# A change to a kernel

A Trainium2 kernel in raw Bass. Each change is traced through the code before it is run; then its result is given, and at the end why.

## The inputs

From the reference program:

~~~python
D_MODEL = 1024
BATCH = 1
SEQ = 512
DEPTH = 2
GRID_W = 64
CTX_LEN = 256
Q_BLOCK = 128
WINDOW = 128
ROPE_BASE = 10000.0
EPS = 1e-6
NEG_INF = -1e30
MLA_HEADS = 8
MLA_NOPE = 64
MLA_ROPE = 32
MLA_V = 64
MLA_Q_RANK = 256
MLA_KV_RANK = 256
GQA_HEADS = 8
GQA_KV_HEADS = 2
GQA_DIM = 64
WIN_HEADS = 8
WIN_KV_HEADS = 2
WIN_DIM = 64
CONV_CH = 512
CONV_K = 3
AB_MIX = MLA_HEADS * MLA_V + GQA_HEADS * GQA_DIM
AB_SPLIT = (MLA_Q_RANK, MLA_KV_RANK, MLA_ROPE,
            GQA_HEADS * GQA_DIM, GQA_KV_HEADS * GQA_DIM, GQA_KV_HEADS * GQA_DIM,
            AB_MIX)
AB_IN = sum(AB_SPLIT)
CD_MIX = WIN_HEADS * WIN_DIM + CONV_CH
CD_SPLIT = (WIN_HEADS * WIN_DIM, WIN_KV_HEADS * WIN_DIM, WIN_KV_HEADS * WIN_DIM,
            CONV_CH, CONV_CH, CONV_CH, CD_MIX)
CD_IN = sum(CD_SPLIT)
PLE_DIM = 256
HEAD_DIM = 128
MIX_WIDTH = D_MODEL
N_HEADS_A = MIX_WIDTH // (2 * HEAD_DIM)
A_QK_DIM = HEAD_DIM // 2
A_V_DIM = HEAD_DIM
N_HEADS_B = MIX_WIDTH // (2 * HEAD_DIM)
QBLK = 128
def setup_inputs(seed=0):
    out = dict(first_inputs(seed))
    for name, value in second_inputs(seed + 1).items():
        if name != "x":
            out[name + "_2"] = value
    return out
def setup_inputs(seed=0):
    import zlib
    import numpy as np
    out = dict(_drawn_inputs(seed))
    spreads = {}
    factors = {'mla_cq_gain': 8.0,
     'mla_ckv_gain': 3.149,
     'mla_q_gain': 8.0,
     'mla_k_gain': 8.0,
     'gqa_q_gain': 8.0,
     'gqa_k_gain': 8.0,
     'win_q_gain': 8.0,
     'win_k_gain': 8.0,
     'win_sink': 8.0,
     'norm_g_2': 5.91,
     'b_forget_2': 8.0,
     'qn_a_2': 8.0,
     'kn_a_2': 8.0,
     'qn_b_2': 8.0,
     'kn_b_2': 8.0,
     'lam_q1_2': 8.0,
     'lam_k1_2': 8.0,
     'lam_q2_2': 2.894,
     'subln_g_2': 8.0,
     'qn_c_2': 8.0,
     'kn_c_2': 8.0}
    for name, (base, spread) in spreads.items():
        noise = np.random.default_rng([zlib.crc32(name.encode()), seed]).standard_normal(out[name].shape)
        drawn = base * np.exp(spread * noise) if base else spread * noise
        out[name] = jnp.asarray(drawn.astype(out[name].dtype))
    for name, factor in factors.items():
        out[name] = (out[name] * factor).astype(out[name].dtype)
    return out
~~~

## The kernel

This version passes the check below. Parts that the changes do not touch are left out, as marked.

~~~python
import math
from contextlib import ExitStack
import numpy as np
import concourse.bass as bass
from concourse import mybir
F32 = mybir.dt.float32
F32R = mybir.dt.float32r
I32 = mybir.dt.int32
ACT = mybir.ActivationFunctionType
ALU = mybir.AluOpType
AX = mybir.AxisListType
P = 128
D = 1024
KT = D // P
NX, NC = 4, 2
NT = NX + NC
XT = list(range(NX))
CT = list(range(NX, NT))
ALL = XT + CT
CW = 512
RAW, SPL = 3, 2
# ... lines 22 to 54 left out
    sel = np.zeros((P, 2))
# ... lines 56 to 60 left out
        self.chunks, self.units, self.splits = [], [], 0
    def chunk(self, name, w, tiles, lhs, evac, split=True, form="row", kts=KT, slabs=2, order=None):
# ... lines 63 to 71 left out
def build(nc, io, out, known):
# ... lines 73 to 79 left out
    def to(name, key, by=1):
        s = sem(name)
        counts[name] += by
        assert (name, key) not in noted, (name, key)
        noted[name, key] = counts[name]
        return s, by
    def at(name, key):
        if known is None:
            return sem(name), 1
        return sem(name), known[name, key]
    with ctx:
# ... lines 91 to 107 left out
        mod_b = sb("mod_b", [P, 2, 24])
        modc = sb("modc", [P, 2, 24, 2])
# ... lines 110 to 116 left out
        sel = sb("sel", [P, 2])
        silu_pad = sb("silu_pad", [P, KT, 32])
# ... lines 119 to 125 left out
        ssq = sb("ssq", [P, 96])
        rstd = sb("rstd", [P, 64])
        heads_rstd = sb("heads_rstd", [P, 96])
        row_ssq = sb("row_ssq", [P, 2, 8])
        row_rstd = sb("row_rstd", [P, 8])
        newton = sb("newton", [P, 96])
        nmax = sb("nmax", [P, 4])
        rsum = sb("rsum", [P, 4])
        rinv = sb("rinv", [P, 16])
# ... lines 135 to 141 left out
        rx = sb("rx", [P, NT, D])
        rz = sb("rz", [P, NT, D])
        gate = sb("gate", [P, 2, D])
        squares = sb("squares", [P, 768])
        lamv = squares[:, 64:320].rearrange("p (a n) -> p a n", a=4)
        mod_b_rows, cvec, silu_tmp = squares[0:48, 384:512], squares[0:16, 512:640], squares[0:16, 640:768]
        hTh, hTl, h2h, buf4, h2l, buf5, cTh, cTl, mla_q, k_twice, kTg, qTl, kTl, more_q, _, k_beside, kTw, both, _, both_low = same_place(
            [("hTh", [P, KT, NT * P], F32R), ("hTl", [P, KT, NT * P], F32R)],
            [("h2h", [P, KT, CW], F32R), ("buf4", [P, NX, CW], F32), ("h2l", [P, KT, CW], F32R), ("buf5", [P, NX, CW], F32)],
            [("cTh", [P, 4, NT * P], F32R), ("cTl", [P, 4, NT * P], F32R), ("mla_q", [P, NT, 768], F32),
             ("k_twice", [P, NT, 2 * P], F32)],
            [("kTg", [P, 2, NT * P], F32R), ("qTl", [P, 2, NT * P], F32R), ("kTl", [P, 2, NT * P], F32R), ("more_q", [P, 2, NT * P], F32R)],
# ... lines 154 to 159 left out
        qTh, kTh, pr1, prT1, qT2, kT2, pr2, prT2, fk, every, qTs, kTs, mod_w_even, whi_third, wlo_third, win_qT, win_kT, win_pr, win_prT = same_place(
            [("qTh", [P, 2, NT * P], F32R), ("kTh", [P, 2, NT * P], F32R)] + [(n_, [P, 2, NT * P], F32) for n_ in ("pr1", "prT1")],
            [(n_, [P, 2, NX * P], F32) for n_ in ("qT2", "kT2", "pr2", "prT2")] + [("fk", [P, 2, CW], F32R), ("every", [P, P], F32R)],
            [(n_, [P, 2, NT * P], F32R) for n_ in ("qTs", "kTs")],
            [("mod_w_even", [P, KT, CW], F32)],
            [("whi_third", [P, 2, CW], F32R), ("wlo_third", [P, 2, CW], F32R)],
            [("win_qT", [P, 4, CW], F32R), ("win_kT", [P, 2, NT * P], F32R), ("win_pr", [P, 2, 5 * P + 1], F32), ("win_prT", [P, 5 * P], F32)])
        cq, gq, kr, buf0, buf1, buf2, pTh, pTl, mod_w_odd, _, kTh_more, qTh_more, kTl_more = same_place(
            [("cq", [P, NT, CW], F32), ("gq", [P, NT, 768], F32), ("kr", [P, NT, 32], F32)],
            [("buf0", [P, NX, CW], F32), ("buf1", [P, NX, CW], F32), ("buf2", [P, NX, CW], F32)],
            [("pTh", [P, 2, CW], F32R), ("pTl", [P, 2, CW], F32R)],
            [("mod_w_odd", [P, KT, CW], F32)],
            [("mla_values", [P, NT, CW], F32)] + [(n_, [P, 2, NT * P], F32R) for n_ in ("kTh_more", "qTh_more", "kTl_more")])
        mla_k = rx[:, :, :].rearrange("p t n -> p (t n)")[:, 0:NT * 768].rearrange("p (t n) -> p t n", t=NT)
# ... lines 174 to 180 left out
        rx_tail = rx[:, :, :].rearrange("p t n -> p (t n)")[:, NT * 768:NT * D]
        cq_tail = cq[:, :, :].rearrange("p t n -> p (t n)")[:, NX * CW:NX * CW + 768]
        psum = ctx.enter_context(nc.psum_tensor("psum", [P, 8, 512], F32))
# ... lines 184 to 201 left out
        def gain(name):
            a, b = gain_at[name]
            return gains[:, a:b]
# ... lines 205 to 212 left out
        def stage(name, items):
            ST[name] = [plan.chunk(f"{name}{i}" if len(items) < 10 else f"{name}_{i}", *it[0], **it[1]) for i, it in enumerate(items)]
# ... lines 215 to 225 stand in the diff
            return (w, tiles, lhs, evac), k
        stage("in1", [proj(win1[:, a:b], ALL, "hT", ("act", (a, b))) for a, b in ((0, 512), (512, 1024), (1024, 1312))]
# ... lines 228 to 260 left out
                    first_bank += len(c["tiles"])
# ... lines 262 to 331 left out
        def groups_of(name, k0, k1, tiles=None):
# ... lines 333 to 349 left out
        COLUMNS = ("gqa", "mla", "win")
        def units_of(name):
            if name in COLUMNS:
                return [(h, t) for h0 in range(0, 8, 2) for t in ((0, 4, 1, 5, 2, 3) if name != "win" else XT) for h in (h0, h0 + 1)]
            if name == "diff":
                return [(h, t) for h in range(4) for t in ((3, 0, 2, 1) if h < 3 else (3, 2, 1, 0))]
            return [(h, t) for h in range(4 if name == "fox" else 8) for t in (3, 0, 2, 1)]
# ... lines 357 to 380 left out
        DK = dict(gqa=64, mla=96, win=64, diff=128, fox=128, odd=128)
# ... lines 382 to 429 left out
        def low_place(kind, h):
            first, second = (qTl, more_q) if kind == "q" else (kTl, kTl_more)
            return (first if h % 4 < 2 else second)[:, h % 2, :]
        def probs(name, j):
            if j % 3 == 2:
                return cq_tail if name == "win" else rx_tail[:, 0:768]
            return (win_pr if name == "win" else pr1)[:, j % 3, :]
        def turned_probs(name, j):
            if name == "win":
                return (win_prT[:, :], gains[:, 0:768], gate[:, 1, 256:D])[j % 3]
            return prT1[:, j % 3, :] if j % 3 < 2 else rx_tail[:, 768:1536]
        def gate_columns(name, m):
            h, t = units_of(name)[2 * m]
            k = h // 2 + (4 if name == "gqa" else 0)
            return (win_zT if name == "win" else zT)[:, k, t * P:(t + 1) * P]
        MIXED = {("mla", p_): p_ for p_ in range(4)} | {("gqa", p_): 4 + p_ for p_ in range(4)} | {("win", p_): p_ for p_ in range(4)}
        def mixed_columns(name, p_):
            k = MIXED[name, p_]
# ... lines 448 to 453 stand in the diff
                  ("mla", 44): ("mla", 2), ("mla", 48): ("gqa", 2), ("mla", 49): ("gqa", 3), ("mla", 51): ("mla", 3),
# ... lines 455 to 497 left out
                    for tiles in ([XT, CT] if wide or name == "win" else [XT]):
# ... lines 499 to 509 left out
        def prep_times(name):
            at_, preps = {}, preps_of(name)
            nxt = 0
            for p_ in preps:
                need = p_[1]
                if need == 0 or need == 1 and name in COLUMNS:
                    at_.setdefault(-1, []).append(p_)
                    continue
                heads = [h for h, _ in units_of(name)]
                h = heads[need]
                g = GROUP[name] if p_[0][0] == "k" else 1
                first = next(j for j, a in enumerate(heads) if a // g == h // g - 1)
                if name in COLUMNS:
                    first = next(j for j, a in enumerate(heads) if a // 2 == h // 2 - 1)
                    before = sum(q_[1] // 12 == need // 12 for q_ in preps[:preps.index(p_)])
                    when = first + (3 * before // 2 if name == "mla" else 2 + 2 * before)
                    if name == "win":
                        when = max(nxt, first + 1)
                else:
                    when = max(nxt, first)
                when = min(when, need - 1)
                at_.setdefault(when, []).append(p_)
                nxt = when + (2 if name in STACKED else 1)
            return at_
        def parts_of(name, p_):
            key, _, _, tiles, dst, d = p_
# ... lines 536 to 567 left out
        def prep_bank(name, p_):
            first = [q_[0] for q_ in prep_times(name)[-1]]
            if p_[0] not in first or name not in BEFORE:
                return 7
            return (7, 6)[first.index(p_[0]) % 2]
        def cols_of(name, t):
# ... lines 574 to 579 stand in the diff
            "cq": (lambda t: heads_view(cq[:, t, 0:256], 1), 1, 256, "mla_cq_gain", ALL, None),
            "ckv": (lambda t: heads_view(cq[:, t, 256:512], 1), 1, 256, "mla_ckv_gain", ALL, None),
            "mq": (lambda t: heads_view(mla_q[:, t, :], 8), 8, 96, "mla_q_gain", ALL, "grid32"),
# ... lines 583 to 612 left out
        def evac_of(cname, t):
            kind = CHUNK_OF[cname]["evac"][1]
            if kind[:3] in ("res", "ple") and not sums_on_gpsimd(cname[:-1], t, int(kind[-1])):
                return summed(cname[:-1], t, int(kind[-1]))
            return ("evac_" + CHUNK_OF[cname]["evac"][0], (cname, t))
# ... lines 618 to 650 left out
        def norm_ready(name, t):
            by = {"gk": ["in12"], "gq": ["in11", "in12"], "cq": ["in10"], "ckv": ["in10"], "mq": ["up0", "up1"], "mk": ["up2", "up3"],
                  "wk": ["in21"], "wq": ["in20"], "qa": ["in30"], "ka": ["in31"], "qb": ["in32"], "kb": ["in33"],
                  "q0": ["in40"], "q1": ["in41"], "k0": ["in42"], "k1": ["in43"], "sub": []}[name]
            return [evac_of(n_, t) for n_ in by] + ([("kr_copied", t)] if name == "mk" else [])
        block = ctx.enter_context(nc.Block())
        @block.sync
        def _(eng):
# ... lines 659 to 710 left out
            first_two = [u for n_ in ("in1", "up") for c in ST[n_] for u in c["units"]]
            for m, u in enumerate(first_two[4:], 4):
                weights(u)
# ... lines 714 to 720 stand in the diff
                    load(mod_tile(n_), io["mod_w"][i][:, k * P:(k + 1) * P].rearrange("(k p) n -> p k n", p=P), f"load_mod{n_ % 4}", n_)
            for u in ahead_of("out1"):
                weights(u)
            eng.wait_ge(*at("heads_turned", ("mla", preps_of("mla")[-1][0])))
# ... lines 725 to 728 left out
            eng.wait_ge(*at("product_v", ("mla", len(units_of("mla")) // 2 - 1)))
# ... lines 730 to 763 left out
        def _(eng):
            reader = {}
            def bank_free(b):
                if b in reader:
                    eng.wait_ge(*at(*reader[b]))
# ... lines 769 to 782 left out
                u, t = c["units"][0], c["tiles"][n_]
# ... lines 784 to 820 left out
                    groups, n_tiles = groups_beside(i), len(c["tiles"])
                    for n_, t in enumerate(c["tiles"]):
# ... lines 823 to 882 left out
            def beside_first(i, n_):
                turns = [("h1", k, g) for item in turns_at.get(("in1", 0, i), []) for k, g in groups_of(*item)]
                if i == 0:
                    places, at_tile = {0: turns[0:1], 1: turns[1:2], 3: turns[2:3], 4: turns[3:4], 5: turns[4:]}, 1
                else:
                    places, at_tile = {2: turns[0:1], 3: turns[1:2], 4: turns[2:3], 5: turns[3:4]}, 0
# ... lines 889 to 891 left out
                    first_modulation(i + 1)
                if i < 3 and n_ == at_tile + 1:
# ... lines 894 to 910 stand in the diff
                for k in range(4):
                    col = modc[:, i, 16 + 4 * j + k, s:s + 1].broadcast_to([P, P])
                    mm = eng.matmul(psum[:, 7, k * P:(k + 1) * P], col, ident[:, :], start=True, stop=True)
                mm.then_inc(*to("spread", (i, s, j)))
                reader[7] = ("spread_copied", (i, s, j))
            def keep_clock(n_):
                bank_free(6)
                for _ in range(n_):
                    mm = eng.transpose(psum[:, 6, 0:P], ident[:, :], ident[:, :])
                kept[0] += 1
                mm.then_inc(*to("clock_kept", kept[0]))
            kept = [0]
            def running_sums():
# ... lines 924 to 928 left out
                mm = eng.matmul(psum[:, 7, 16:32], ones, gates, start=True, stop=True)
                mm.then_inc(*to("cumsum", 0))
# ... lines 931 to 937 stand in the diff
                "odd": [("vector", ("normed", n_, t)) for n_ in ("k0", "q0") for t in XT]}
            values_of = {"diff": ("in37",), "fox": ("in38", "in34"), "odd": ("in46", "in47")}
            def prep(name, p_):
                key, _, rows, tiles, _, d = p_
                if p_[0] == prep_times(name)[-1][0][0]:
                    for w_ in ready_of[name]:
                        eng.wait_ge(*at(*w_))
# ... lines 945 to 950 stand in the diff
                    mm = eng.transpose(psum[0:m_, b, n_ * P:(n_ + 1) * P], rows(t), ident[:, :])
                mm.then_inc(*to("heads_turned", (name, key)))
                reader[b] = copied(name, p_)
            def wait_heads(name, j, waited):
                for p_ in preps_of(name):
                    if p_[1] <= j and p_[0] not in waited:
                        waited.add(p_[0])
                        eng.wait_ge(*at(*copied(name, p_)))
            def turn_probs(name, i, place):
                nb = len(blocks_of(name, units_of(name)[i][1]))
                eng.wait_ge(*at("exps", (name, i)))
                nb0 = first_blocks(name, units_of(name)[i][1])
                for b0, b1, bk in ((0, nb0, 4), (nb0, nb, 5))[::-1 if name in COLUMNS else 1]:
                    if b0 >= nb:
                        continue
                    bank_free(bk)
                    for b in range(b0, b1):
                        mm = eng.transpose(psum[:, bk, (b - b0) * P:(b - b0 + 1) * P], place[:, b * P:(b + 1) * P], ident[:, :])
                    mm.then_inc(*to("probs_turned", (name, i, int(b0 > 0))))
                    reader[bk] = ("probs_a" if b0 == 0 else "probs_b", (name, i))
            def copies_ready(name, i):
# ... lines 972 to 984 stand in the diff
                            reader[b] = ("exps", (name, j))
# ... lines 986 to 994 left out
                        for a, b, c0 in spans:
                            dst = psum_flat[:, s0 * 512 + c0:s0 * 512 + c0 + b - a]
                            if name in STACKED:
                                eng.matmul(shaped(dst, ks(a, b)), q_, ks(a, b), start=True, stop=False)
                                mm = eng.matmul(shaped(dst, kl(a, b)), q_, kl(a, b), start=False, stop=True)
                            else:
                                eng.matmul(dst, q_, ks(a, b), start=True, stop=False)
                                eng.matmul(dst, q_, low_place("k", h)[0:DK[name], a:b], start=False, stop=False)
                                mm = eng.matmul(dst, low_place("q", h)[0:DK[name], t * P:(t + 1) * P], ks(a, b), start=False, stop=True)
                        mm.then_inc(*to("scores", (name, j)))
                    for what in preps_at(name, j):
                        prep(*what)
                    if j in KEEP.get(name, {}):
# ... lines 1008 to 1018 stand in the diff
                        bl = blocks_of(name, t)
                        for n_, b in enumerate(bl):
# ... lines 1021 to 1023 left out
                        eng.wait_ge(*at("vector", ("inverse", name, m)))
                        for e in range(2):
                            col = rinv[:, 2 * (m % 4) + e:2 * (m % 4) + e + 1].broadcast_to([P, 64])
# ... lines 1027 to 1032 stand in the diff
                qT, kT, pr, prT = temps(name)
                units, preps = units_of(name), prep_times(name)
                dk, dv = DK[name], DV[name]
                n_units, waited = len(units), set()
                for n_ in values_of[name]:
                    for t in XT:
                        eng.wait_ge(*at(*evac_of(n_, t)))
                for j in range(n_units + LAG + 1):
                    if j < n_units:
                        h, t = units[j]
                        wait_heads(name, j, waited)
# ... lines 1044 to 1070 left out
            def pair_attention():
# ... lines 1072 to 1076 left out
                for n_ in range(len(PAIR) + BEHIND_SCORES + 1):
# ... lines 1078 to 1116 left out
                    if 0 <= i < len(PAIR):
# ... lines 1118 to 1121 left out
                        for b in range(t + 1):
                            mm = eng.matmul(psum[:, b6, 0:P], prT2[:, i % 2, b * P:(b + 1) * P], v_rows(name, h, b), start=b == 0, stop=b == t)
                        mm.then_inc(*to("product_v", (name, j)))
# ... lines 1125 to 1132 left out
            turn_first(0)
            for group in groups_of("h1", 0, 2, XT):
# ... lines 1135 to 1142 stand in the diff
            column_attention("win")
            products("out2")
# ... lines 1145 to 1155 left out
        def _(eng):
# ... lines 1157 to 1226 left out
            def products(*names, beside=None, then=None):
# ... lines 1228 to 1231 left out
                        for m, t in enumerate(c["tiles"]):
# ... lines 1233 to 1238 left out
                for m, (name, i, n_, u) in enumerate(flat):
                    if u not in done:
# ... lines 1241 to 1246 stand in the diff
                        if n_ == 0:
                            evacuations(flat[m - 1][3]["chunk"])
# ... lines 1249 to 1259 left out
            def prep(name, p_):
                key, _, _, tiles, dst, d = p_
# ... lines 1262 to 1289 left out
            def probs_free(name, j):
                t = units_of(name)[j][1]
                last_part = 0 if name in COLUMNS else int(len(blocks_of(name, t)) > first_blocks(name, t))
                eng.wait_ge(*at("probs_turned", (name, j, last_part)))
            def copy_probs(name, i, place, reader):
                nb, nb0 = len(blocks_of(name, units_of(name)[i][1])), first_blocks(name, units_of(name)[i][1])
                if nb > nb0:
                    eng.wait_ge(*at("probs_turned", (name, i, 1)))
                    if reader is not None:
                        eng.wait_ge(*at("product_v", reader))
                    eng.activation(place[:, nb0 * P:nb * P], psum[:, 5, 0:(nb - nb0) * P], ACT.Copy).then_inc(*to("probs_b", (name, i)))
            def mix_hi(name, p_):
# ... lines 1302 to 1320 stand in the diff
                    c, r = divmod(j - 8, 7)
                    if name == "win" and r == 0 and 0 <= c < NX:
                        eng.wait_ge(*at("convolved", c))
                        eng.activation(hTh[:, 4 + c, 0:CW], colb[:, c, :], ACT.Copy).then_inc(*to("conv_hi", c))
                    if (name, j) in MIX_HI:
                        mix_hi(*MIX_HI[name, j])
            def attention(name):
                _, _, pr, prT = temps(name)
                units, preps = units_of(name), prep_times(name)
# ... lines 1330 to 1343 left out
            def pair_attention():
                for n_ in range(len(PAIR) + BEHIND_SCORES + 1):
                    if n_ < len(PAIR):
# ... lines 1347 to 1353 left out
                        for m in range(2 if name == "diff" else 1):
                            c_ = pair_column(n_, m)
# ... lines 1356 to 1362 left out
                    if 0 <= i < len(PAIR):
                        name, j, h, t, w = pair_size(i)
                        eng.wait_ge(*at("probs_turned", (name, j)))
                        if i >= 2:
                            eng.wait_ge(*at("product_v", PAIR[i - 2]))
                        eng.activation(prT2[:, i % 2, 0:w], psum[:, 4 + i % 2, 0:w], ACT.Copy).then_inc(*to("probs_act", (name, j)))
                    i = n_ - BEHIND_SCORES - 1
                    if 0 <= i < len(PAIR) and PAIR[i][0] == "diff":
                        name, j, h, t, w = pair_size(i)
# ... lines 1372 to 1385 stand in the diff
                        eng.wait_ge(*at(*summed("out1", XT[-1], j2)))
                eng.wait_ge(*at("spread", (i, s_, j)))
                eng.activation(gate[:, s_, j * CW:(j + 1) * CW], psum[:, 7, :], ACT.Copy).then_inc(*to("spread_copied", (i, s_, j)))
# ... lines 1389 to 1391 left out
            eng.activation(mod_b[:, :, :].rearrange("p i k -> p (i k)"), psum[:, 6, 0:48], ACT.Copy).then_inc(*to("mod_b_copied", 0))
            eng.wait_ge(*at("silu_zero", 0))
            eng.wait_ge(*at("c_turned", 0))
            eng.activation(silu_pad[:, :, 0:2], psum[:, 7, 0:16].rearrange("p (s k) -> p k s", s=2), ACT.Copy).then_inc(*to("c_copied", 0))
# ... lines 1396 to 1412 left out
            def tables(where):
# ... lines 1414 to 1418 left out
                eng.activation(sin2[:, :, :], turns[:, :, :], ACT.Sin).then_inc(*to("sin", 0))
                eng.activation(cos2[:, :, :], ang[:, :, :], ACT.Sin).then_inc(*to("sin", 1))
# ... lines 1421 to 1428 stand in the diff
                if where[0:2] == ("out1", 3) and where[2] in (1, 2):
                    for t in (XT[0:2], XT[2:4])[where[2] - 1]:
# ... lines 1431 to 1461 left out
        def _(eng):
            last = [None]
            def note(name, key):
                last[0] = (name, key)
                return to(name, key)
            def after_last():
                if last[0] is not None:
                    eng.wait_ge(*at(*last[0]))
            step = [0]
            def small():
                step[0] += 1
                return note("vector", ("step", step[0]))
# ... lines 1474 to 1585 left out
                        eng.scalar_tensor_tensor(out=out_, in0=x, scalar=gain_c[:, tr["gain"], k:k + 1], in1=h_,
                                                 op0=ALU.mult, op1=ALU.subtract).then_inc(*note("turn_lo", (name, k, g[0])))
# ... lines 1588 to 1622 left out
                        for m, t in enumerate(c["tiles"]):
# ... lines 1624 to 1648 left out
            def first_head(name, p_):
                if name in ROUNDED:
                    return low(name, p_)
                key, _, _, tiles, dst, d = p_
                eng.wait_ge(*at("heads_turned", (name, key)))
                eng.tensor_copy(dst, psum[0:d, prep_bank(name, p_), 0:len(tiles) * P]).then_inc(*note("heads_copied_v", (name, key)))
# ... lines 1655 to 1701 left out
            def maximum(name, j):
                h, t = units_of(name)[j]
                w, s0 = cols_of(name, t), score_bank(j)
                sc, m, bias = psum_flat[:, s0 * 512:s0 * 512 + w], nmax[:, j % 4:j % 4 + 1], bias_of(name, t)
                eng.wait_ge(*at("scores", (name, j)))
                after_last()
                if bias is None:
                    eng.tensor_reduce(m, sc, AX.X, ALU.min).then_inc(*note("nmax", (name, j)))
                else:
                    most = nsink[:, h:h + 1] if name == "win" else 3.0e38
                    eng.tensor_tensor_reduce(sc, sc, bias, 1.0, most, ALU.add, ALU.min, m).then_inc(*note("nmax", (name, j)))
            def copy_probs(name, i, place, reader):
                nb = first_blocks(name, units_of(name)[i][1])
                eng.wait_ge(*at("probs_turned", (name, i, 0)))
# ... lines 1716 to 1745 stand in the diff
                for p_ in preps[-1]:
                    first_head(name, p_)
# ... lines 1748 to 1813 left out
            eng.tensor_tensor(ang[:, :, :], ang[:, :, :], cos2[:, :, :], ALU.add).then_inc(*small())
# ... lines 1815 to 1820 left out
            after_last()
# ... lines 1822 to 1827 stand in the diff
            norm_stats("gq", ALL)
            for i, t in enumerate(ALL):
# ... lines 1830 to 1835 left out
            eng.tensor_tensor(nlam[:, :], lame[:, 1:2], lame[:, 0:1], ALU.subtract).then_inc(*small())
            after_last()
# ... lines 1838 to 1851 stand in the diff
            def query_squares(tiles):
                view, h, d, _, _, _ = norms["mq"]
                for t in tiles:
                    for w_ in norm_ready("mq", t):
                        eng.wait_ge(*at(*w_))
                    after_last()
                    eng.tensor_tensor(squares[:, 0:h * d].rearrange("p (h d) -> p h d", h=h), view(t), view(t), ALU.mult).then_inc(*small())
                    reduce_heads("mq", t)
            root_of = {"mla": (heads_rstd[:, :], 96), "sub": (rstd[:, 0:16], 128)}
            def root_steps(n_, r):
# ... lines 1862 to 1865 left out
                if r == 0:
                    eng.tensor_scalar(x, x, 1.0 / d, EPS, ALU.mult, ALU.add).then_inc(*small())
# ... lines 1868 to 1870 left out
                    refine(y, x, n_heads, ("root", n_) if r == 4 else None)
            for n_ in (0, 2):
# ... lines 1873 to 1880 stand in the diff
            products("out1", 2)
            products("out1", 3)
# ... lines 1883 to 1890 left out
            def conv(j):
                c, r = divmod(j - 9, 7)
                if r == 0 and 0 <= c < NX:
# ... lines 1894 to 1900 stand in the diff
            eng.memset(f32(fk[:, :, :]), 0.0).then_inc(*small())
            eng.memset(f32(every[:, :]), 1.0).then_inc(*small())
            for n_ in ("qa", "ka", "qb", "kb"):
                norm(n_)
            for t in XT:
                eng.wait_ge(*at(*evac_of("in34", t)))
            after_last()
            bf = gain("b_forget_2").unsqueeze(1).broadcast_to([P, NX, 4])
            eng.tensor_tensor(flog[:, :, :], flog[:, :, :], bf, ALU.add).then_inc(*small())
# ... lines 1910 to 1929 left out
        def _(eng):
# ... lines 1931 to 1943 left out
            def note(name, key):
                last[0] = (name, key)
                return to(name, key)
            def after_last():
                if last[0] is not None:
                    eng.wait_ge(*at(*last[0]))
            step = [0]
            def small():
# ... lines 1952 to 1976 stand in the diff
                eng.wait_ge(*at("vector", ("normed", "wq", NX - 1)))
                for c in range(NX):
                    for n_ in ("in23", "in24", "in25", "in26"):
                        eng.wait_ge(*at("evac_act", (n_, c)))
# ... lines 1981 to 1984 left out
                    for tap, to_, from_ in ((0, slice(1, CW), slice(0, CW - 1)), (2, slice(0, CW - 1), slice(1, CW))):
                        after_last()
                        eng.tensor_scalar(squares[:, 0:CW], u, conv_w[:, tap, c:c + 1], None, ALU.mult).then_inc(*small())
# ... lines 1988 to 2033 left out
                for t in c["tiles"][::2]:
# ... lines 2035 to 2103 left out
def kernel(**inputs):
# ... lines 2105 to 2109 left out
    for _ in range(2):
        nc = bacc.Bacc("TRN2", target_bir_lowering=False, num_devices=1)
        io = {n: nc.dram_tensor(n + "_in", a.shape, mybir.dt.from_np(a.dtype), kind="ExternalInput").ap()
# ... lines 2113 to 2117 left out
~~~

## The check

Each version is built for the chip and then run in the instruction-level simulator with its race detector on. The run must end, and the outputs must be finite and agree with the reference within bounds. A version can fail by a data race, a semaphore race, a deadlock, NaN or inf, wrong values, a read of memory that it has not written, or a refusal by the build. The simulator fills memory that was never written with NaN and refuses most reads of bytes that still belong to an earlier tile.

## Change 1, to the kernel above

~~~diff
--- before.py
+++ after.py
@@ -215,11 +215,20 @@
         MOD = [(0, m) for m in range(16, 24)] + [(1, m) for m in range(24)]
         LAST_GATE = [7, len(MOD) - 1]
         def mod_tile(n_):
-            return rx[:, n_ % 4, :].rearrange("p (k m) -> p k m", k=KT)
+            place = rx[:, n_ % 4, :]
+            if n_ >= 30:
+                place = (rx_tail, prT1[:, :, :].rearrange("p a n -> p (a n)"))[n_ - 30][:, 0:KT * P]
+            return place.rearrange("p (k m) -> p k m", k=KT)
         def mod_row(n_):
+            if n_ >= 30:
+                return prT1[:, 1, (n_ - 28) * P:(n_ - 27) * P]
             return rx[:, NX, n_ % 2 * P:(n_ % 2 + 1) * P]
+        def mod_bank(n_):
+            return 6 if n_ == 31 else 7
+        def mod_pair(n_):
+            return (2 * n_ - 8, 2 * n_ - 7) if 4 <= n_ < 4 + len(MOD) // 2 else ()
         def mods_beside(n_):
-            return (2 * n_ - 8, 2 * n_ - 7) if 4 <= n_ < 4 + len(MOD) // 2 else ()
+            return mod_pair(n_) if n_ < 19 else ()
         def mod_w(piece):
             return (mod_w_even, mod_w_odd)[piece % 2]
         def proj(w, tiles, lhs, evac, **k):
@@ -448,6 +457,10 @@
             if name == "win":
                 return win_zT[:, k, :], hTh[:, k, 0:CW], hTl[:, k, 0:CW]
             return zT[:, k, :], hTh[:, k, :], hTl[:, k, :]
+        def places(*names):
+            return [(name, j) for name in names for j in range(len(units_of(name)) + 4 * (name == names[-1]))]
+        def product_of(place):
+            return place[0], place[1] // 2
         def pair_done(name, p_):
             return ("mixed", (name, (p_ + 1) * (4 if name == "win" else 6) - 1))
         MIX_HI = {("mla", 39): ("gqa", 0), ("mla", 40): ("gqa", 1), ("mla", 41): ("mla", 0), ("mla", 42): ("mla", 1),
@@ -574,6 +587,9 @@
             return len(blocks_of(name, t)) * P
         def heads_view(ap, h):
             return ap.rearrange("p (h d) -> p h d", h=h)
+        shared_squares = squares[:, 512:512 + NT * 32].rearrange("p (t d) -> p t d", t=NT)
+        def key_squares(n_):
+            return squares[:, n_ % 2 * 256:n_ % 2 * 256 + 256].rearrange("p (h d) -> p h d", h=4)
         norms = {
             "gk": (lambda t: heads_view(gq[:, t, 0:128], 2), 2, 64, "gqa_k_gain", ALL, "grid64"),
             "gq": (lambda t: heads_view(gq[:, t, 256:768], 8), 8, 64, "gqa_q_gain", ALL, "grid64"),
@@ -714,7 +730,7 @@
                 if m == 6:
                     eng.wait_ge(*at("rows_act", ("rows", "1", XT[-1])))
                     eng.wait_ge(*at("vector", ("rows", "1", CT[-1])))
-                for n_ in mods_beside(m - 2):
+                for n_ in mod_pair(m - 2):
                     if n_ >= 4:
                         eng.wait_ge(*at("mod_product", n_ - 4))
                     i, k = MOD[n_]
@@ -894,17 +910,24 @@
                     turn_first(i + 1)
             def modulation_tile(n_):
                 eng.wait_ge(*at(f"load_mod{n_ % 4}", n_))
-                bank_free(7)
+                b = mod_bank(n_)
+                bank_free(b)
                 for k in range(KT):
                     q = 32 * (k % 4)
-                    mm = eng.matmul(psum[q:q + 32, 7, 0:P], silu_pad[:, k, :], mod_tile(n_)[:, k, :], start=k < 4, stop=k >= 4)
+                    mm = eng.matmul(psum[q:q + 32, b, 0:P], silu_pad[:, k, :], mod_tile(n_)[:, k, :], start=k < 4, stop=k >= 4)
                 mm.then_inc(*to("mod_product", n_))
-                reader[7] = ("mod_rows", n_)
+                reader[b] = ("mod_rows", n_)
             def turn_modulation(n_):
                 eng.wait_ge(*at("mod_rows", n_))
-                bank_free(7)
-                eng.matmul(psum[:, 7, 0:2], mod_row(n_), sel[:, :], start=True, stop=True).then_inc(*to("mod_turned", n_))
-                reader[7] = ("mod_columns", n_)
+                b = mod_bank(n_)
+                bank_free(b)
+                eng.matmul(psum[:, b, 0:2], mod_row(n_), sel[:, :], start=True, stop=True).then_inc(*to("mod_turned", n_))
+                reader[b] = ("mod_columns", n_)
+            def start_modulation(j):
+                if j < 2:
+                    modulation_tile(30 + j)
+                if j > 0:
+                    turn_modulation(29 + j)
             def spread_gate(i, s, j):
                 eng.wait_ge(*at("mod_columns", LAST_GATE[i]))
                 bank_free(7)
@@ -931,7 +954,7 @@
                 reader[7] = ("vector", ("fcum",))
             ready_of = {
                 "gqa": [("keys_twice", ("gqa", 1))] + [("vector", ("normed", "gq", t)) for t in ALL],
-                "mla": [("gpsimd", ("normed", n_, t)) for n_ in ("mq", "mk") for t in ALL] + [evac_of("up3", t) for t in ALL],
+                "mla": [evac_of("up3", t) for t in ALL],
                 "win": [("keys_twice", ("win", 1))] + [("vector", ("normed", "wq", t)) for t in XT],
                 "diff": [("vector", ("normed", n_, t)) for n_ in ("qa", "ka") for t in XT],
                 "fox": [("vector", ("normed", n_, t)) for n_ in ("qb", "kb") for t in XT] + [("vector", ("fcum",))],
@@ -945,6 +968,9 @@
                 if name == "odd" and key[1] == 4:
                     for t in XT:
                         eng.wait_ge(*at("vector", ("normed", key[0] + "1", t)))
+                if name == "mla" and key[1] == 0:
+                    for t in tiles:
+                        eng.wait_ge(*at("gpsimd", ("normed", "m" + key[0], t)))
                 b, m_ = prep_bank(name, p_), turned_rows(name, p_)
                 bank_free(b)
                 for n_, t in enumerate(tiles):
@@ -972,13 +998,13 @@
                 eng.wait_ge(*at("probs_a", (name, i)))
                 if len(blocks_of(name, units_of(name)[i][1])) > first_blocks(name, units_of(name)[i][1]):
                     eng.wait_ge(*at("probs_b", (name, i)))
-            def column_attention(name):
-                units, preps = units_of(name), prep_times(name)
-                n_units, waited = len(units), set()
-                for j in range(n_units + 3):
-                    if j < n_units:
+            def column_attention(*names):
+                seq, waited = places(*names), {name: set() for name in names}
+                for n_, (name, j) in enumerate(seq[:-1]):
+                    units = units_of(name)
+                    if j < len(units):
                         h, t = units[j]
-                        wait_heads(name, j, waited)
+                        wait_heads(name, j, waited[name])
                         s0 = score_bank(j)
                         for b in range(s0, s0 + 2):
                             bank_free(b)
@@ -1008,11 +1034,14 @@
                         keep_clock(KEEP[name][j])
                     if (name, j) in LEAD_COLUMNS:
                         lead_tile(*LEAD_COLUMNS[name, j])
-                    if 2 <= j < n_units + 2:
-                        turn_probs(name, j - 2, probs(name, j - 2))
-                    m, r = divmod(j - 4, 2)
-                    if m >= 0 and r == 0:
-                        h, t = units[2 * m]
+                    if name == "gqa" and j < 3:
+                        start_modulation(j)
+                    if 2 <= n_ < len(seq) - 2:
+                        turn_probs(*seq[n_ - 2], probs(*seq[n_ - 2]))
+                    if n_ >= 4 and n_ % 2 == 0:
+                        place_now, (name, j2) = (name, j), seq[n_ - 4]
+                        m = j2 // 2
+                        h, t = units_of(name)[j2]
                         for e in range(2):
                             copies_ready(name, 2 * m + e)
                         bank_free(6)
@@ -1027,6 +1056,7 @@
                             mm = eng.matmul(psum[64 * e:64 * e + 64, 6, P:2 * P], col, ident[:, :], start=True, stop=True)
                         mm.then_inc(*to("product_v", (name, m)))
                         reader[6] = ("mixed", (name, m))
+                        name, j = place_now
                     if (name, j) in spread_at:
                         spread_gate(*spread_at[name, j])
             def attention(name):
@@ -1135,8 +1165,7 @@
                 turn_group("h1", *group)
             products("in1")
             products("up")
-            column_attention("gqa")
-            column_attention("mla")
+            column_attention("gqa", "mla")
             products("out1")
             reader[1] = ("vector", ("row_rstd", "2"))
             products("in2")
@@ -1241,6 +1270,7 @@
                         split_hi(u)
                     if names[0] == "in1":
                         for k in mods_beside(m - 1):
+                            mod_rows(k)
                             mod_columns(k)
                     if m > 0:
                         turns(*flat[m - 1][:3])
@@ -1302,19 +1332,26 @@
                 eng.wait_ge(*at(*pair_done(name, p_)))
                 m, hi, _ = mixed_columns(name, p_)
                 eng.activation(hi, m, ACT.Copy).then_inc(*to("mix_hi", (name, p_)))
-            def column_attention(name):
-                units, preps = units_of(name), prep_times(name)
-                for j in range(len(units) + 4):
+            def column_attention(*names):
+                seq = places(*names)
+                if "gqa" in names:
+                    mod_rows(30)
+                for n_, (name, j) in enumerate(seq):
+                    units = units_of(name)
                     if (name, j - 1) in spread_at:
                         spread(*spread_at[name, j - 1])
                     for what in preps_at(name, j):
                         prep(*what)
-                    if 2 <= j < len(units) + 2:
-                        copy_probs(name, j - 2, turned_probs(name, j - 2), (name, (j - 5) // 2) if j >= 5 else None)
+                    if 2 <= n_ < len(seq) - 2:
+                        copy_probs(*seq[n_ - 2], turned_probs(*seq[n_ - 2]), product_of(seq[n_ - 5]) if n_ >= 5 else None)
                     if j < len(units):
-                        if j >= 3:
-                            probs_free(name, j - 3)
+                        if n_ >= 3:
+                            probs_free(*seq[n_ - 3])
                         exponentials(name, j, probs(name, j))
+                    if name == "gqa" and j < 2:
+                        if j == 0:
+                            mod_rows(31)
+                        mod_columns(30 + j)
                     if (name, j) in LEADS:
                         lead, n_ = LEADS[name, j]
                         split_hi(ahead_of(lead)[n_])
@@ -1372,14 +1409,15 @@
                         eng.wait_ge(*at("product_v", (name, j)))
                         eng.activation(buf6[:, t, h * P:(h + 1) * P], psum[:, pair_bank(i), 0:P], ACT.Copy, scale=rinv[:, 2 * (i % 8):2 * (i % 8) + 1])\
                            .then_inc(*to("mixed_act", (name, j)))
-            def mod_columns(n_):
-                i, k = MOD[n_]
+            def mod_rows(n_):
                 eng.wait_ge(*at("mod_product", n_))
                 if n_ >= 2:
                     eng.wait_ge(*at("mod_turned", n_ - 2))
-                eng.activation(mod_row(n_), psum[:, 7, 0:P], ACT.Copy).then_inc(*to("mod_rows", n_))
+                eng.activation(mod_row(n_), psum[:, mod_bank(n_), 0:P], ACT.Copy).then_inc(*to("mod_rows", n_))
+            def mod_columns(n_):
+                i, k = MOD[n_]
                 eng.wait_ge(*at("mod_turned", n_))
-                eng.activation(modc[:, i, k, :], psum[:, 7, 0:2], ACT.Identity, bias=mod_b[:, i, k:k + 1]).then_inc(*to("mod_columns", n_))
+                eng.activation(modc[:, i, k, :], psum[:, mod_bank(n_), 0:2], ACT.Identity, bias=mod_b[:, i, k:k + 1]).then_inc(*to("mod_columns", n_))
             def spread(i, s_, j):
                 if (i, j) == (1, 0):
                     for j2 in range(2):
@@ -1421,8 +1459,7 @@
                 eng.wait_ge(*at("vector", ("lam2", 1)))
                 eng.activation(lame[:, :], lam2[:, :], ACT.Exp).then_inc(*to("lam_exp", 0))
             products("in1", "up", beside=tables)
-            column_attention("gqa")
-            column_attention("mla")
+            column_attention("gqa", "mla")
             def first_squares(where):
                 if where in SQUARES:
                     square_rows("2", *SQUARES[where])
@@ -1716,30 +1753,31 @@
                 if reader is not None:
                     eng.wait_ge(*at("product_v", reader))
                 eng.tensor_copy(place[:, 0:nb * P], psum[:, 4, 0:nb * P]).then_inc(*note("probs_a", (name, i)))
-            def column_attention(name, beside=lambda j: None):
-                units, preps = units_of(name), prep_times(name)
-                for p_ in preps[-1] if name == "win" else ():
-                    first_head(name, p_)
-                for j in range(len(units) + 4):
-                    if j < len(units):
+            def column_attention(*names, beside):
+                seq = places(*names)
+                for p_ in prep_times("win")[-1] if "win" in names else ():
+                    first_head("win", p_)
+                for n_, (name, j) in enumerate(seq):
+                    if j < len(units_of(name)):
                         maximum(name, j)
                     for what in preps_at(name, j):
                         low(*what)
-                    if 2 <= j < len(units) + 2:
-                        copy_probs(name, j - 2, turned_probs(name, j - 2), (name, (j - 5) // 2) if j >= 5 else None)
-                    m, r = divmod(j - 5, 2)
-                    if m >= 0 and r == 0:
-                        z = gate_columns(name, m)
-                        eng.wait_ge(*at("product_v", (name, m)))
+                    if 2 <= n_ < len(seq) - 2:
+                        copy_probs(*seq[n_ - 2], turned_probs(*seq[n_ - 2]), product_of(seq[n_ - 5]) if n_ >= 5 else None)
+                    if n_ >= 5 and n_ % 2:
+                        name2, m = product_of(seq[n_ - 5])
+                        z = gate_columns(name2, m)
+                        eng.wait_ge(*at("product_v", (name2, m)))
                         eng.tensor_tensor(z, psum[:, 6, P:2 * P], z, ALU.mult).then_inc(*small())
                         after_last()
-                        eng.tensor_tensor(z, psum[:, 6, 0:P], z, ALU.mult).then_inc(*note("mixed", (name, m)))
-                    m, r = divmod(j - 3, 2)
-                    if m >= 0 and r == 0 and m < len(units) // 2:
-                        eng.wait_ge(*at("exps", (name, 2 * m + 1)))
+                        eng.tensor_tensor(z, psum[:, 6, 0:P], z, ALU.mult).then_inc(*note("mixed", (name2, m)))
+                    if n_ >= 3 and n_ % 2 and n_ < len(seq) - 1:
+                        name2, m = product_of(seq[n_ - 3])
+                        eng.wait_ge(*at("exps", (name2, 2 * m + 1)))
                         c_, r_ = 2 * m % 4, 2 * (m % 4)
-                        eng.reciprocal(rinv[:, r_:r_ + 2], rsum[:, c_:c_ + 2]).then_inc(*note("vector", ("inverse", name, m)))
-                    beside(j)
+                        eng.reciprocal(rinv[:, r_:r_ + 2], rsum[:, c_:c_ + 2]).then_inc(*note("vector", ("inverse", name2, m)))
+                    if name != "mla":
+                        beside(j)
             def attention(name):
                 _, _, _, prT = temps(name)
                 units, preps = units_of(name), prep_times(name)
@@ -1822,6 +1860,8 @@
             eng.tensor_scalar(nsink[:, :], sink[:, :], -1.0, None, ALU.mult).then_inc(*small())
             for n_, kind in (("gqa_q_gain", "gqa"), ("mla_q_gain", "mla"), ("win_q_gain", "win"), ("qn_a_2", "diff"), ("qn_b_2", "fox")):
                 eng.tensor_scalar(gain(n_), gain(n_), -SCALE[kind], None, ALU.mult).then_inc(*small())
+            after_last()
+            eng.tensor_tensor(gain("mla_q_gain")[:, 0:64], gain("mla_q_gain")[:, 0:64], gain("mla_k_gain")[:, 0:64], ALU.mult).then_inc(*small())
             eng.tensor_scalar(gain("subln_g_2"), gain("subln_g_2"), 1.0 - LAM_INIT, None, ALU.mult).then_inc(*small())
             for n_ in ("cq", "ckv", "gk"):
                 norm(n_)
@@ -1838,14 +1878,28 @@
             eng.tensor_scalar(nlam[:, :], nlam[:, :], -LAM_INIT, None, ALU.add).then_inc(*small())
             def mla_norms(j):
                 if j < NT:
-                    eng.wait_ge(*at("squares_g", ("mk", j)))
-                    reduce_heads("mk", j)
+                    reduce_keys(NT + j)
+                    if j == NT - 1:
+                        after_last()
+                        keys = ssq[:, NT * 8:2 * NT * 8].rearrange("p (t h) -> p t h", t=NT)
+                        shared = newton[:, 0:NT].unsqueeze(2).broadcast_to([P, NT, 8])
+                        eng.tensor_tensor(keys, keys, shared, ALU.add).then_inc(*small())
                 elif j < NT + 4:
                     for r in ((0, 1), (2,), (3,), (4,))[j - NT]:
                         root_steps("mla", r)
+            def reduce_keys(n_):
+                half_, t = divmod(n_, NT)
+                a = NT * 8 + t * 8 + half_ * 4
+                eng.wait_ge(*at("squares_g", ("mk", n_)))
+                after_last()
+                eng.tensor_reduce(ssq[:, a:a + 4], key_squares(n_), AX.X, ALU.add).then_inc(*note("vector", ("reduced", "mk", n_)))
+            def shared_keys():
+                eng.wait_ge(*at("squares_g", ("kr", 0)))
+                after_last()
+                eng.tensor_reduce(newton[:, 0:NT], shared_squares, AX.X, ALU.add).then_inc(*note("vector", ("reduced", "kr", 0)))
             def reduce_heads(n_, t):
                 _, h, d, _, _, _ = norms[n_]
-                i = (0 if n_ == "mq" else NT) + t
+                i = t
                 after_last()
                 eng.tensor_reduce(ssq[:, i * h:(i + 1) * h], squares[:, 0:h * d].rearrange("p (h d) -> p h d", h=h), AX.X, ALU.add)\
                    .then_inc(*note("vector", ("reduced", n_, t)))
@@ -1873,8 +1927,10 @@
                 query_squares(ALL[3 * n_ // 2:3 * n_ // 2 + 3])
                 for p_ in prep_times("gqa")[-1][n_:n_ + 2]:
                     first_head("gqa", p_)
-            column_attention("gqa", mla_norms)
-            column_attention("mla")
+            shared_keys()
+            for t in ALL:
+                reduce_keys(t)
+            column_attention("gqa", "mla", beside=mla_norms)
             products("out1", 0)
             products("out1", 1)
             row_stats("2", XT, bank=1)
@@ -1894,7 +1950,7 @@
                     eng.wait_ge(*at("conv_hi", c))
                     eng.tensor_tensor(hTl[:, 4 + c, 0:CW], colb[:, c, :], f32(hTh[:, 4 + c, 0:CW]), ALU.subtract)\
                        .then_inc(*note("conv", ("lo", c)))
-            column_attention("win", conv)
+            column_attention("win", beside=conv)
             products("out2")
             products("in3", 0)
             row_stats("3", XT)
@@ -1952,25 +2008,29 @@
                 step[0] += 1
                 return note("gpsimd", ("step", step[0]))
             def mla_norms():
-                view, h, d, _, _, _ = norms["mk"]
-                for t in ALL:
-                    for w_ in norm_ready("mk", t):
-                        eng.wait_ge(*at(*w_))
-                    eng.wait_ge(*at("vector", ("reduced",) + (("mk", t - 1) if t else ("mq", NT - 1))))
-                    sq = squares[:, 0:h * d].rearrange("p (h d) -> p h d", h=h)
+                eng.wait_ge(*at("vector", ("reduced", "mq", NT - 1)))
+                eng.tensor_tensor(shared_squares, kr[:, :, :], kr[:, :, :], ALU.mult).then_inc(*note("squares_g", ("kr", 0)))
+                for n_ in range(2 * NT):
+                    half_, t = divmod(n_, NT)
+                    eng.wait_ge(*at("evac_act", (f"up{2 + half_}", t)))
+                    if n_ >= 2:
+                        eng.wait_ge(*at("vector", ("reduced", "mk", n_ - 2)))
+                    rows = mla_k[:, t, :].rearrange("p (h d) -> p h d", h=8)[:, 4 * half_:4 * half_ + 4, 0:64]
                     after_last()
-                    eng.tensor_tensor(sq, view(t), view(t), ALU.mult).then_inc(*note("squares_g", ("mk", t)))
+                    eng.tensor_tensor(key_squares(n_), rows, rows, ALU.mult).then_inc(*note("squares_g", ("mk", n_)))
                 eng.wait_ge(*at("vector", ("root", "mla")))
-                for name, roots in (("mq", heads_rstd[:, 0:48]), ("mk", heads_rstd[:, 48:96])):
+                for name, roots in (("mk", heads_rstd[:, 48:96]), ("mq", heads_rstd[:, 0:48])):
                     view, h, d, g, _, kind = norms[name]
-                    gg = gain(g).unsqueeze(1).broadcast_to([P, h, d])
+                    first = 64 if name == "mk" else 0
+                    gg = gain(g)[:, first:d].unsqueeze(1).broadcast_to([P, h, d - first])
                     for t in ALL:
                         r = roots[:, t * h:(t + 1) * h].unsqueeze(2).broadcast_to([P, h, d])
                         after_last()
                         eng.tensor_tensor(view(t), view(t), r, ALU.mult).then_inc(*small())
                         after_last()
                         turned = t in XT
-                        eng.tensor_tensor(view(t), view(t), gg, ALU.mult).then_inc(*(small() if turned else note("gpsimd", ("normed", name, t))))
+                        part = view(t)[:, :, first:d]
+                        eng.tensor_tensor(part, part, gg, ALU.mult).then_inc(*(small() if turned else note("gpsimd", ("normed", name, t))))
                         if turned:
                             rope(name, t)
             def conv():
~~~

### Trace

1. Hunks in order.
- `mod_tile`/`mod_row`/`mod_bank`: modulation tiles 30 and 31 move to `rx_tail` and `prT1`, their rows to `prT1[:, 1, 256:512]`, and tile 31 to bank 6. `mod_pair` keeps the old range; `mods_beside` now stops at 18.
- `places`, `product_of`: one place list over several names.
- `shared_squares` is columns 512:704 of `squares`; `key_squares` is two halves of 256.
- Sync: loads go by `mod_pair`.
- PE: bank choice, `start_modulation`, split waits for mla preps, merged `column_attention`.
- ACT: `mod_rows` is split from `mod_columns`; merged loop.
- DVE: merged loop, product of the mla gains, `reduce_keys`, `shared_keys`.
- GpSimd: twelve half-tile squares, squares of `kr`, key gain only on columns 64:96, mk before mq.

2. Sizes. `rx_tail` has 6*1024 - 6*768 = 1536 floats, and tile 30 takes 1024. `prT1` flattened has 1536: tile 31 takes 0:1024, `mod_row(30)` takes 768+256 = 1024:1152, and `mod_row(31)` takes 1152:1280. These are disjoint and inside. In its group `prT1` begins at float 4608, while `mod_w_even` ends at 4096 and `whi_third`/`wlo_third` at 2048. The load cannot strike them.

3. Loads. `mod_pair(19)` gives (30, 31), reached at m = 21 as before, behind `mod_product` 26 and 27. Is rx row 5 dead by then? Sync waited at m == 6 on `("rows", "1", CT[-1])`, which is tile 5, and rows 0 to 4 were already reused after that same place. mla_k ends at float 4608, exactly where the tail begins, so up2/up3 evacuations miss tile 30.

4. First trips of the modulation handshake. ACT runs `mod_rows(30)` before its loop and waits for `mod_product` 30. PE at j=0: scores 0, preps at 0, then `modulation_tile(30)` with `bank_free(7)`. Could reader[7] be a copy that ACT makes only inside its loop? That would be a cycle. `prep_times` for gqa gives the second pair need 12, first 0, `when = 0 + 2 + 2*before`, so 2 at the earliest. No gqa prep falls on 0 or 1. The first copies precede the DVE loop through `first_head`. No cycle shows; the body of `preps_at` is left out.

5. Next trips. ACT n_=0: exps 0, then `mod_rows(31)` waits for PE j=1, which runs scores 1 in the other bank pair, tile 31 in bank 6, then `turn_modulation(30)` in bank 7. ACT `mod_columns(30)` follows. ACT n_=1: exps 1, `mod_columns(31)` waits for PE j=2. PE j=2 needs exps 0 (done), preps into bank 7 behind `("mod_columns", 30)` (done), then turns row 31 in bank 6 behind `("mod_rows", 31)` (done). Every wait has an earlier supplier.

6. Overwrites of the borrowed space. Exponentials of j=2 write `rx_tail` 0:256; ACT itself waited for `mod_product` 30. The turned copy of j=0 writes `prT1` 0:768 after `probs_turned` 0, issued on PE at j=2 after tile 31. The copy of j=1 covers both rows, and waits for PE at j=3, after the turn of row 31 at j=2. The Trainium skill's TensorE page says matmuls complete in program order, so both are ordered.

7. Bank 6 accumulation. Tile 31 uses `start=k < 4`, one start per quadrant. The PSUM page of the Trainium skill clears bits per bank and quadrant; no other group is open in bank 6 before the first product at n_=4, which frees on `("mod_columns", 31)`. `keep_clock` at j=2 would first wait for `mod_rows` 31, and the turn then overwrites it in PE order.

8. Merged loop arithmetic. gqa has 48 places, mla 52, total 100. PE covers 0..98. Turns at n_=2..97 handle entries 0..95. Products at even 4..98 reach entry 94, m=23. DVE gates at odd 5..99 reach 94; reciprocals at odd 3..97 reach 94. For win: 36 places, reciprocals to 33, m=15, gates to 35. All complete.

9. Slots at the seam, n_=48. 48%3, 48%4 and 48%2 are all 0, so probs, nmax, rsum and score banks continue their rotation; rinv uses m%4, and 24%4=0. The turned slot reused at n_ is guarded by `product_of(seq[n_ - 5])`: for n_=50, entry 45, gqa m=22, issued by PE at 48. Good.

10. Clobbered names. PE's `for n_, b in enumerate(bl)` changes `n_`, and ACT's `lead, n_ = LEADS` too, but neither is read later in the trip. PE restores `name, j = place_now`. `units` stays that of mla while gqa is finished, yet both lists are equal. Do dropped gqa places 48..51 carry any prep, lead or spread? `preps_at`, `LEADS` and `spread_at` are left out; unresolved, a residual risk.

11. Key sums. DVE calls `shared_keys`, waiting on `squares_g` kr; GpSimd gives it after `("reduced", "mq", 5)`, which DVE has already posted. Does GpSimd read `kr` before in11 is evacuated? DVE waited for up0/up1 evacuations, later on ACT than in11, so it is carried. GpSimd n_=2 waits for reduced 0; DVE reduces 0..5 before the loop, 6..11 at j=0..5. n_=11 waits for 9, reduced at j=3. No cycle.

12. Is `newton` intact from `shared_keys` to j=5? The DVE work printed between is `reduce_keys`, maximum, low, copies, gates and reciprocals; `refine` first comes with `root_steps` at j=7. The indices 48 + t*8 + half*4 fill 48:96. The sum of 64 plain and 32 shared squares still divides by 96. `newton` broadcast to [P, 6, 8] matches `keys`.

13. Removed wait: `norm_ready("mk", t)` held `("kr_copied", t)`. GpSimd now scales all 96 columns after only `root mla`. The squares no longer read columns 64:96, so only the scaling needs the copy. The writer of `kr_copied` is left out; if it is GpSimd, `after_last` covers it, if ACT before up3, the evac chain does. This stays open.

14. Values. Columns 0:64 are not rotated, so the key gain folded into the query gain gives the same dot product. `after_last()` stands before that multiply, following the -SCALE factors. The rotary 32 columns keep their own gain before `rope`. Head 0's preps wait for `"m" + key[0]` on their tiles, keys then queries, the order GpSimd uses.

15. Weighing. No printed line yields a fault. The riskiest new access is tile 31 and its rows in `prT1`, closed by `probs_turned` being issued after the turn of row 31. The open points are the unseen `kr_copied` writer (a race if uncovered) and the unseen place tables (a missing key or a hang). The forecast is a pass.

Verdict before the run: it passes the check (chance of passing: 77 in 100).

### Result

The version failed with a data race.

~~~text
RaceCondition: Single-core race (core 0)
READ(gq) without proper synchronization with prior op WRITE(kTh_more) which is Activation instruction #329, but this READ is only synchronized with Activation instructions through #327.
Prior Instruction I-12049 : ACT Activation wait:S[heads_turned]>=21 out=[dt.float32r@kTh_more_set:[[1536, 96], [1, 512]]] in=[dt.float32@psum_set+3584:[[4096, 96], [1, 512]], 0, 1, 0] func=ActivationFunctionType.Copy  update:S[heads_copied]++1
Current Instruction I-3490 :  PE Matmult wait:S[mixed]>=22 out=[dt.float32@psum_set+3072:[[4096, 64], [1, 128]]] in=[dt.float32@rx_set+5376:[[6144, 128], [1, 128]], dt.float32@gq_set+192:[[4608, 128], [1, 64]]] start_tensor_calc=True stop_tensor_calc=False tile_size=(128, 64) tile_position=(0, 0) 
~~~

## Trying a fix

The PE matmul reads `gq_set+192`, tile 0's values of gqa's second key head, with turned probabilities at `rx_set+5376`, into bank 6. ACT instruction #329 writes floats 0:512 of `kTh_more`, which lies on `gq`. `mixed` >= 22 is the wait of product m=22, now run at n_=48, which is mla j=0; m=23 follows at n_=50, j=2. `prep_times` gives mla's second pair (need 12, first 0) places 0, 1, 3 and on, so two turns precede m=23. The first one's copies go over values still to be read. The merged `column_attention` set this off; the separate loops finished gqa's products first. The repair puts both turns after m=23 on PE, so that `heads_turned` orders every copy. Moving only this pair to `3 + before` does so; later pairs keep their places.

~~~diff
--- before.py
+++ after.py
@@ -536,5 +536,6 @@
                     first = next(j for j, a in enumerate(heads) if a // 2 == h // 2 - 1)
                     before = sum(q_[1] // 12 == need // 12 for q_ in preps[:preps.index(p_)])
-                    when = first + (3 * before // 2 if name == "mla" else 2 + 2 * before)
+                    late = 3 + before if need < 24 else 3 * before // 2
+                    when = first + (late if name == "mla" else 2 + 2 * before)
                     if name == "win":
                         when = max(nxt, first + 1)
~~~

The first second-pair turn moves to mla j=3, n_=51, after product 23 in PE order, and each copy waits for `heads_turned`. If, as is likely, the pair has eight preps, they take places 3 to 10, one each, still ending before need 12. All three engines read the same table, so bank 7 keeps one order. The risk is an unseen lead, spread or seam hazard behind the first race; it is moderate, and a pass is expected. Chance of passing: 80 in 100.

The patched version passed the check.

The run fits the second pair's turn at mla place 0 being the fault, and shows no second one behind it; the patched version was not run on a chip. The patch cures the fault. It gives up the overlap of that pair's preparation with gqa's last two products. `3 + before` also delays some later turns that were already safe; clamping the place to at least 3 would also put every turn of the pair after product 23, but that was not run. "Eight preps" rests on left-out lines, and so does the statement that all three engines read the same table, since the body of `preps_at` is not printed.

## Why change 1 failed

The Trainium skill says matmuls complete in program order, so a copy that waits for a turn issued after the last value product comes after that product's reads. A turn issued before it gives no such order. Formerly `column_attention("gqa")` issued all its products before mla place 0, and that protected the values. The rule is the message's missing order plus the code's overlap. A chip would be harmed: keys could be multiplied as values (not run).

The trace in hindsight. What step 9 says of the slots holds, but its check of the seam was too narrow. It tested place 48 only for rotating slots (`probs`, `nmax`, `rsum`, score banks, `rinv`), assuming nothing else was shared by late gqa work and early mla work.

Step 4 ran `prep_times` for gqa only and never its mla branch. Step 10 asked which gqa places were dropped, not what the mla preps at place 48 write. The `same_place` list with `"kTh_more", "qTh_more", "kTl_more"` after `mla_values` shows three sets of 1536 floats, exactly the 4608 of `gq`. Step 8 gave the rule that puts entries 44 and 46 at places 48 and 50, which was enough to see the overlap. Step 15's "No printed line yields a fault" is false: the riskiest access was not tile 31 but the early mla copy over `gq`.

The open `kr_copied` wait of step 13 is untouched by the repair, so the patched version has it too; there the simulator reported no race. For the chip it stays unsettled.

To carry over. When two phases run one after the other are merged into one pipeline, list each buffer that the second phase writes and that aliases an operand of the first phase. Then check that each such write is ordered after the first phase's last read of those bytes, which here is its last delayed product.
